# A change to a kernel

A Trainium2 kernel in Tile. Each change is traced through the code before it is run; then its result is given, and at the end why.

## The inputs

From the reference program:

~~~python
D_MODEL = 1024
BATCH = 1
SEQ = 512
DEPTH = 2
N_MEM = 256
BLOCK_Q = 128
MIX_WIDTH = D_MODEL
MEM_WIDTH = D_MODEL // 4
MAIN_WIDTH = MIX_WIDTH - MEM_WIDTH
MEM_HEADS = 4
MEM_DIM = MEM_WIDTH // MEM_HEADS
MLA_V = 64
MLA_HEADS = MAIN_WIDTH // MLA_V
MLA_NOPE = 64
MLA_ROPE = 32
MLA_QK = MLA_NOPE + MLA_ROPE
Q_LORA = 384
KV_LORA = 256
ROPE_THETA = 10000.0
MAX_POS_OFFSET = 4096
FOX_DIM = 64
FOX_HEADS = MAIN_WIDTH // FOX_DIM
EPS = 1e-6
N_A = (DEPTH + 1) // 2
N_B = DEPTH // 2
A_IN = Q_LORA + KV_LORA + MLA_ROPE + MEM_WIDTH + MIX_WIDTH
B_IN = 3 * MAIN_WIDTH + FOX_HEADS + MEM_WIDTH + MIX_WIDTH
CHUNK = 64
HGRN_BLOCK = 16
SB_BLOCK = 128
N_EVEN = (DEPTH + 1) // 2
N_ODD = DEPTH // 2
A_HEADS = 4
A_DK = 128
A_DV = 128
A_QK = A_HEADS * A_DK
A_V = A_HEADS * A_DV
B_HEADS = 4
B_HD = 128
B_WIDTH = B_HEADS * B_HD
P_EVEN = 2 * A_QK + 2 * A_V + 3 * B_WIDTH
MIX_EVEN = A_V + B_WIDTH
C_HEADS = 8
C_DQK = 64
C_DV = 128
C_QK = C_HEADS * C_DQK
C_V = C_HEADS * C_DV
def setup_inputs(seed=0):
    out = dict(first_inputs(seed))
    for name, value in second_inputs(seed + 1).items():
        if name != "x":
            out[name + "_2"] = value
    return out
def setup_inputs(seed=0):
    import zlib
    import numpy as np
    out = dict(_drawn_inputs(seed))
    spreads = {}
    factors = {'norm_pre': 2.839,
     'norm_post': 4.898,
     'mem_norm': 8.0,
     'q_norm_a': 6.825,
     'kv_norm_a': 4.431,
     'ada_b_2': 2.892,
     'norm_mix_g_2': 8.0,
     'norm_ffn_g_2': 8.0,
     'hgrn_norm_g_2': 8.0,
     'odd_conv_b_2': 64.0,
     'odd_norm_g_2': 64.0,
     'ffn_conv_b_2': 21.402,
     'final_g_2': 8.195,
     'odd_conv_w_2': 5.505}
    for name, (base, spread) in spreads.items():
        noise = np.random.default_rng([zlib.crc32(name.encode()), seed]).standard_normal(out[name].shape)
        drawn = base * np.exp(spread * noise) if base else spread * noise
        out[name] = jnp.asarray(drawn.astype(out[name].dtype))
    for name, factor in factors.items():
        out[name] = (out[name] * factor).astype(out[name].dtype)
    return out
~~~

## The kernel

This version passes the check below. Parts that the changes do not touch are left out, as marked.

~~~python
from contextlib import ExitStack
import numpy as np
import concourse.bass as bass
import concourse.tile as tile
from concourse import mybir
F32 = mybir.dt.float32
F32R = mybir.dt.float32r
BF16 = mybir.dt.bfloat16
I32 = mybir.dt.int32
U8 = mybir.dt.uint8
AF = mybir.ActivationFunctionType
ALU = mybir.AluOpType
AX = mybir.AxisListType
PSUM = bass.MemoryType.PSUM
S = 512
D = 1024
# ... lines 17 to 22 stand in the diff
    out = np.zeros((w.shape[0], len(idx)), w.dtype)
    at = idx >= 0
    out[:, at] = w[:, idx[at]]
    return out
UNIT = 1024
def _units(kt, c, by_token):
    if kt * c <= UNIT:
        return [(0, kt, 0, c)]
# ... lines 31 to 34 left out
def _chunk(w, by_token=False):
    k, c = w.shape
    w = w.reshape(k // 128, 128, c).transpose(1, 0, 2)
    return np.concatenate([np.ascontiguousarray(w[:, k0:k1, c0:c1]).ravel()
                           for k0, k1, c0, c1 in _units(k // 128, c, by_token)])
# ... lines 40 to 87 left out
SQ4 = [_r(256 * i, 256 * i + 256) for i in range(4)]
# ... lines 89 to 93 left out
    def add(name, a):
        VOFF[name] = (sum(p.shape[1] for p in parts), a.shape[1])
        parts.append(a.astype(a.dtype))
# ... lines 97 to 151 left out
def _pack(i):
# ... lines 153 to 170 left out
    put("w_even_out", f("even_w_out_2")[0], SQ4)
    put("w_odd", f("odd_w_in_2")[0], _plan_odd(), (1, 4, 7, 10))
    put("w_odd_out", f("odd_w_out_2")[0], SQ4)
    for l in range(2):
        put(f"w_fin{l}", f("ffn_w_in_2")[l], _plan_ffn_in())
        w = f("ffn_w_out_2")[l]
        a[f"w_fout{l}"] = np.concatenate(
            [_chunk(w[128 * g0:128 * g1, 256 * n:256 * n + 256]) for g0, g1 in FFN_GROUPS for n in range(4)])
        w = f("ada_w_2")[l]
        a[f"w_ada{l}"] = np.concatenate(
            [_chunk(w[128 * k:128 * k + 128, 512 * n:512 * n + 512]) for n in range(12) for k in range(KT)])
    return a
class _Emit:
    def __init__(self, ctx, tc, ap):
        self.tc, self.nc, self.ap = tc, tc.nc, ap
        P = lambda name, bufs, **k: ctx.enter_context(tc.tile_pool(name=name, bufs=bufs, **k))
        self.cst = P("cst", 1)
        self.wst = P("wst", 3)
        self.whl = P("whl", 3)
        self.quad = P("quad", 11)
        self.ph = P("ph", 6)
        self.hd = P("hd", 6)
        self.vp = P("vp", 2)
        self.adap = P("adap", 1)
        self.tmp = P("tmp", 4)
        self.sm = P("sm", 4)
        self.fillers, self.late = [], 1000
        self.ps_acc = P("ps_acc", 2, space=PSUM)
        self.ps_sc = P("ps_sc", 2, space=PSUM)
        self.ps_tr = P("ps_tr", 2, space=PSUM)
        self.ps_o = P("ps_o", 2, space=PSUM)
    def q(self, dt=F32):
        return self.quad.tile([128, 4, S], dt, name="quad", tag="quad")
    def pairs(self):
        while True:
            t = self.q(F32R)
            yield t[:, 0], t[:, 1]
            yield t[:, 2], t[:, 3]
    def p2(self, dt=F32):
        return self.ph.tile([128, S], dt, name="ph", tag="ph")
    def h(self, dt=F32):
        return self.hd.tile([128, S], dt, name="hd", tag="hd")
    def tm(self, dt=F32):
        return self.tmp.tile([128, S], dt, name="tmp", tag="tmp")
    def s(self, n):
        return self.sm.tile([128, n], F32, name="sm", tag=f"sm{n}")
    def acc(self):
        return self.ps_acc.tile([128, S], F32, name="acc", tag="acc")
    def v(self, name, k=None):
        o, n = VOFF[name]
        return self.vecs[:, o:o + n] if k is None else self.vecs[:, o + k:o + k + 1]
    def fill(self, n=1):
        for _ in range(n):
            if self.fillers:
                with self.tc.high_priority(offset=-self.late):
                    self.fillers.pop(0)()
    def act_set(self, name):
        self.tc.keep_in_program_order(self.nc.scalar.preload_act_table_set(name))
    def split(self, src, out):
        hi, lo = out
        self.nc.scalar.copy(hi, src)
        self.nc.vector.tensor_tensor(lo, src, hi.bitcast(F32), op=ALU.subtract)
        return hi, lo
    def weights(self, name, off, kt, c, by_token=False):
        nc = self.nc
        units = _units(kt, c, by_token)
        got = {}
        def load(u):
            k0, k1, c0, c1 = units[u]
            kn, cn = k1 - k0, c1 - c0
            o = off + sum(128 * (b - a) * (e - d) for a, b, d, e in units[:u])
            view = lambda t: t[:, :kn * cn].rearrange("p (k c) -> p k c", c=cn)
            st = self.wst.tile([128, UNIT], F32, name="wst", tag="wst")
            d = self.ap[name]
            nc.sync.dma_start(st[:, :kn * cn], bass.AP(tensor=d.tensor, offset=d.offset + o,
                                                       ap=[[kn * cn, 128], [1, kn * cn]]))
            hi = self.whl.tile([128, UNIT], F32R, name="whi", tag="whi")
            lo = self.whl.tile([128, UNIT], F32R, name="wlo", tag="wlo")
            nc.scalar.copy(hi[:, :kn * cn], st[:, :kn * cn])
            nc.vector.tensor_tensor(lo[:, :kn * cn], st[:, :kn * cn], hi[:, :kn * cn].bitcast(F32), op=ALU.subtract)
            return view(hi), view(lo)
        def get(k, c0, n):
            for u, (k0, k1, a, b) in enumerate(units):
                if k0 <= k < k1 and a <= c0 < b:
                    if u not in got:
                        got[u] = load(u)
                    hi, lo = got[u]
                    return hi[:, k - k0, c0 - a:c0 - a + n], lo[:, k - k0, c0 - a:c0 - a + n]
        return get, c
    def mm3(self, out, lh, ll, rh, rl, start, stop):
        mm = self.nc.tensor.matmul
        mm(out, lh, rh, start=start, stop=False)
        mm(out, lh, rl, start=False, stop=False)
        mm(out, ll, rh, start=False, stop=stop)
    def chunks(self, name, plan, kt):
        off = 0
        for c in plan:
# ... lines 268 to 305 stand in the diff
        nc.vector.tensor_reduce(nm, ps[:, :n], axis=AX.X, op=ALU.max, negate=True)
        P = self.tmp.tile([128, S], F32, name="P", tag="tmp")[:, :n]
        sm = self.s(1)
        nc.scalar.activation(P, ps[:, :n], AF.Exp, bias=nm, accum_out=sm)
        rs = self.s(1)
        nc.vector.reciprocal(rs, sm)
        nc.vector.tensor_scalar(P, P, rs, None, op0=ALU.mult)
        tr = self.ps_tr.tile([128, S], F32, name="tr", tag="tr")
# ... lines 314 to 327 left out
            ps = self.ps_sc.tile([128, S], F32, name="sc", tag="sc")
# ... lines 329 to 345 left out
        Y[j] = self.split(gate, next(self.ynew))
# ... lines 347 to 354 left out
                    ps = self.ps_sc.tile([128, S], F32, name="sc", tag="sc")
# ... lines 356 to 361 left out
    def setup(self):
        nc, cst, ap = self.nc, self.cst, self.ap
# ... lines 364 to 385 left out
        self.negones = cst.tile([128, 128], F32, name="negones")
        nc.vector.memset(self.negones, -1.0)
        self.one = cst.tile([128, 1], F32, name="one")
# ... lines 389 to 391 left out
        self.mod = []
        self.km, self.vm = [], []
    def rope_tables(self):
# ... lines 395 to 397 left out
        nc.scalar.dma_start(pi_, bass.AP(tensor=p.tensor, offset=p.offset, ap=[[0, 128], [1, S]]))
# ... lines 399 to 406 left out
        for i in range(2):
            m, ph, phn = (self.rope_c[:, c:c + 1] for c in (2 * i, 2 * i + 1, 4 + i))
# ... lines 409 to 416 left out
            nc.vector.tensor_scalar(ang, ang, ph, float(np.float32(3.1415925)), op0=ALU.add, op1=ALU.min)
            nc.vector.tensor_scalar(ang, ang, float(np.float32(-3.1415925)), None, op0=ALU.max)
            t = self.p2()
            nc.scalar.activation(t, ang, AF.Sin)
            out.append(t)
        self.rope = out
    def mem_kv(self):
# ... lines 424 to 430 stand in the diff
            hi, lo = mh[:, k], ml[:, k]
# ... lines 432 to 444 stand in the diff
        vm = self.cst.tile([128, 2, 256], F32, name=f"vm{l}")
        self.km.append(km)
        self.vm.append(vm)
        def ev_k(i, ps):
            nc.vector.tensor_tensor(km[:, i], ps, self.rm, op=ALU.mult)
        def ev_v(i, ps):
            nc.scalar.activation(vm[:, i], ps, AF.Copy, scale=self.rmT[:, i:i + 1])
        self.gemm_t(self.weights(f"w_mem{l}", 0, KT, 256), self.M, ev_k, n=256)
        self.gemm_n(self.weights(f"w_mem{l}", KT * 128 * 256, KT, 256, True), self.M, ev_v, nt=2)
    def modulations(self):
        nc = self.nc
        self.cs = self.cst.tile([128, KT], F32, name="cs")
        nc.scalar.activation(self.cs, self.v("c"), AF.Silu)
        ps = self.ps_o.tile([128, S], F32, name="adaps", tag="o")
        for l in range(2):
            m = self.cst.tile([128, 48], F32, name=f"mod{l}")
            self.mod.append(m)
            for n in range(12):
                self.fillers.append(lambda l=l, n=n: self.ada(l, n, ps[:, 64 * l:64 * l + 48]))
            self.fillers.append(lambda l=l, m=m: nc.vector.tensor_tensor(
                m, ps[:, 64 * l:64 * l + 48], self.v(f"ada_b{l}"), op=ALU.add))
    def ada(self, l, n, ps):
        nc = self.nc
        acc = self.adap.tile([128, S], F32, name="ada_acc", tag="ada_acc")
        for k in range(KT):
            st = self.adap.tile([128, S], F32, name="ada_st", tag="ada_st", bufs=2)
            d = self.ap[f"w_ada{l}"]
            nc.sync.dma_start(st, bass.AP(tensor=d.tensor, offset=d.offset + (KT * n + k) * 128 * S,
                                            ap=[[S, 128], [1, S]]))
            c = self.cs[:, k:k + 1]
            if k == 0:
                nc.vector.tensor_scalar(acc, st, c, None, op0=ALU.mult)
            else:
                nc.vector.scalar_tensor_tensor(acc, st, c, acc, op0=ALU.mult, op1=ALU.add)
# ... lines 479 to 498 stand in the diff
            self.nc.vector.scalar_tensor_tensor(o, ps, scale, self.r, op0=ALU.mult, op1=ALU.mult)
            return o
        return ev
    def gates(self, name, offs, X):
        G = [self.q(), self.q()]
        G = [G[k // 4][:, k % 4] for k in range(KT)]
        for n, o in enumerate(offs):
            def ev(i, ps):
                g = G[2 * n + i]
                self.nc.vector.tensor_tensor(g, ps, self.r, op=ALU.mult)
                self.nc.scalar.activation(g, g, AF.Silu)
# ... lines 510 to 537 stand in the diff
        nc.vector.tensor_tensor(self.r2, self.r, self.r, op=ALU.mult)
        offs = [o for o, _ in self.chunks("w_in0", _plan_in0(), KT)]
        W = lambda i: self.weights("w_in0", offs[i], KT, 256)
        new = self.pairs()
        CQ, CK = [], []
        ssq, ssk = self.sumsq(), self.sumsq()
        def low(dst, ss, gain):
            def ev(ps):
                g = self.v(gain, len(dst))
                hi, lo = next(new)
                nc.scalar.activation(hi, ps, AF.Copy, scale=g)
                nc.vector.scalar_tensor_tensor(lo, ps, g, hi.bitcast(F32), op0=ALU.mult, op1=ALU.subtract)
                ss.add(ps)
                dst.append((hi, lo))
# ... lines 552 to 567 left out
        qm = []
        evm = self.scaled(0.125)
        self.gemm_t(W(3), X, lambda i, ps: qm.append(evm(ps)))
        eq = self.low_rank(ssq.total(), "q_norm", 384)
        fq = self.tm()
        nc.vector.scalar_tensor_tensor(fq, eq, 96.0 ** -0.5, self.r, op0=ALU.mult, op1=ALU.mult)
        FQ = [self.p2() for e in range(2)]
# ... lines 575 to 577 left out
            nc.vector.tensor_copy(FQ[e][b:b + 64], fq[b:b + 64])
        ek = self.low_rank(ssk.total(), "kv_norm", 256)
# ... lines 580 to 586 stand in the diff
                nc.scalar.activation(V[i][:, 384 * g:384 * g + 384], ps, AF.Copy, scale=fkT[:, i:i + 1])
            self.gemm_n(self.weights("w_vup", o, 2, c, True), CK, ev_v)
        G = self.gates("w_in0", offs[4:], X)
        Y, self.ynew = [None] * KT, self.pairs()
        self.act_set(LN_EXP)
        self.mem_attention(0, qm, G, Y)
        oq = [o for o, _ in self.chunks("w_qup", _plan_qup(), 3)]
        ok = [o for o, _ in self.chunks("w_kup", _plan_kup(), 2)]
        for j in range(6):
            Q = []
            def ev_q(i, ps):
                q = self.h()
                nc.vector.tensor_tensor(q, ps, FQ[i], op=ALU.mult)
                Q.append(q)
            kb = KB[j % 2]
            def ev_k(i, ps):
                nc.vector.tensor_tensor(kb[0:64, 0], ps[0:64], fk[0:64], op=ALU.mult)
                nc.vector.tensor_tensor(kb[64:128, 1], ps[64:128], fk[64:128], op=ALU.mult)
            self.gemm_t(self.weights("w_qup", oq[j], 3, 256), CQ, ev_q)
            self.gemm_t(self.weights("w_kup", ok[j], 2, 128), CK, ev_k)
            PTs = [self.causal_scores(Q[e], kb[:, e]) for e in range(2)]
# ... lines 608 to 614 stand in the diff
    def log_sigmoid(self, z, out):
        nc = self.nc
        nc.scalar.activation(out, z, AF.Abs)
# ... lines 618 to 631 stand in the diff
            z, l, F, o = self.tm(), self.tm(), self.tm(), self.tm()
            nc.vector.tensor_tensor(z, ps, self.r, op=ALU.mult)
# ... lines 634 to 637 left out
            for dst, a in ((LF, 0), (RF, 64)):
                nc.vector.memset(dst[64 - a:128 - a].bitcast(F32), -1.0 if a == 0 else 1.0)
                hi = self.tm(F32R)
                nc.vector.tensor_copy(hi[a:a + 64], F[a:a + 64])
                nc.vector.tensor_copy(dst[a:a + 32], hi[a:a + 32].bitcast(F32))
# ... lines 643 to 656 stand in the diff
        self.mem_attention(1, qm, G, Y)
        evk = self.scaled(1.0)
        for j in range(6):
            QK = []
            self.gemm_t(W(9 + j), X, lambda i, ps: QK.append((evm if i == 0 else evk)(ps)))
            PTs = []
            for e in range(2):
                lf = self.h(F32R)
                nc.vector.tensor_scalar(lf, LF.bitcast(F32), self.hot[:, 2 * j + e:2 * j + e + 1], None, op0=ALU.mult)
                r = slice(64 * e, 64 * e + 64)
                PTs.append(self.causal_scores(QK[0][r], QK[1][r], (lf, RF)))
# ... lines 668 to 704 stand in the diff
        junk = self.tm()
        i = 0
        for ps in ps_list:
            for u in range(ps.shape[1]):
                nc.scalar.activation(junk[:, 128 * i:128 * i + 128], ps[:, u, :128], AF.Square, accum_out=ss[:, i:i + 1])
                i += 1
        if rd is not None:
            nc.vector.tensor_tensor(ss, ss, rd, op=ALU.mult)
# ... lines 713 to 715 left out
        nc.gpsimd.tensor_tensor(c, ss, self.mhalf, op=ALU.pow)
        if rd is not None:
            nc.vector.tensor_tensor(c, c, rd, op=ALU.mult)
        on = self.tm().rearrange("p (i d) -> p i d", d=128)
        i = 0
        for ps in ps_list:
# ... lines 722 to 724 left out
            i += u
        tr = self.ps_tr.tile([128, S], F32, name="tr", tag="tr")
# ... lines 727 to 733 stand in the diff
        lb, om = self.cst.tile([128, 4], F32, name="lb"), self.cst.tile([128, 4], F32, name="om")
        z = self.v("lb")
        e, c = self.s(4), self.s(4)
        nc.vector.tensor_tensor(e, z, z, op=ALU.subtract)
        nc.scalar.activation(e, e, AF.Exp)
        nc.vector.reciprocal(c, e)
# ... lines 740 to 746 stand in the diff
        Y, self.ynew = [None] * KT, self.pairs()
# ... lines 748 to 760 stand in the diff
                def ev(i, ps):
                    if i == 0:
                        nc.scalar.activation(f, ps, AF.Sigmoid)
                        nc.scalar.activation(k, ps, AF.Sigmoid, scale=-1.0)
                        nc.vector.tensor_scalar(f, f, om[:, h:h + 1], lb[:, h:h + 1], op0=ALU.mult, op1=ALU.add)
                        nc.vector.tensor_scalar(k, k, om[:, h:h + 1], None, op0=ALU.mult)
                    else:
                        nc.scalar.copy(q, ps)
                        nc.vector.tensor_tensor(qf, ps, f, op=ALU.mult)
# ... lines 770 to 772 left out
        for p in range(2):
            V = self.vp.tile([128, 2, 768], F32, name="V", tag="V").rearrange("p a b -> p (a b)")
            V = V[:, :1024].rearrange("p (a b) -> p a b", b=256)
            self.gemm_n(W(8 + 3 * p), X, lambda i, ps: nc.scalar.copy(V[:, i], ps))
            for u in range(2):
                h = 2 * p + u
                q, k = (self.h() for _ in range(2))
                def ev(i, ps):
                    if i == 0:
                        nc.scalar.activation(q, ps, AF.Copy, scale=128.0 ** -0.5)
                    else:
# ... lines 784 to 790 stand in the diff
        Sd, So = St[:, :512].rearrange("p (j t) -> p j t", t=128), St[:, 512:1280]
        nc.gpsimd.memset(Sd, 0.0)
        tot = f
        for l in range(-1, 9):
            a = q if l < 0 else qf
            if l >= 1:
# ... lines 797 to 803 left out
                if l < 8:
                    nt = self.tm()[:, :nb]
                    nc.vector.tensor_tensor(nt, tv[:, :, 0], tv[:, :, 1], op=ALU.mult)
                    tot = nt
            ps = self.ps_sc.tile([128, S], F32, name="sc", tag="sc")
# ... lines 809 to 825 left out
        off = {0: 0, 1: 384, 2: 640}
# ... lines 827 to 831 left out
        tr = self.head_norm([po], None)
        yt = self.tm()
        nc.vector.scalar_tensor_tensor(yt, tr, self.v("hgrn_g", h), gate, op0=ALU.mult, op1=ALU.mult)
        Y[h] = self.split(yt, next(self.ynew))
    def stick_head(self, h, q, k, V, Y):
# ... lines 837 to 840 left out
        for j in reversed(range(4)):
            a = 128 * j
            d = slice(a, a + 128)
            ps = self.ps_sc.tile([128, S], F32, name="sc", tag="sc")
# ... lines 845 to 851 left out
            for m in range(3, j, -1):
                nc.tensor.matmul(ps[:, 128 * m:], self.negones, L[:, m, 128 * m:], start=False, stop=False,
# ... lines 854 to 857 left out
        for j in range(4):
            nc.tensor.matmul(po[:, 128 * j:], V[:, j], A[:, j, 128 * j:], start=j == 0, stop=j == 3)
# ... lines 860 to 868 stand in the diff
        g = slice(32, 40)
        a = self.p2()
        M = self.p2()
        aT = self.cst.tile([128, 4, 8], F32, name="aT")
        en = self.cst.tile([128, 4, 8], F32, name="en")
        nhot = self.cst.tile([128, 8], F32, name="nhot")
        nc.vector.tensor_scalar(nhot, self.hot[:, 0:8], -1.0, None, op0=ALU.mult)
        def ev_gate(i, ps):
# ... lines 877 to 885 left out
            nc.vector.tensor_tensor(a[g], ig[g], F[g], op=ALU.subtract)
# ... lines 887 to 889 left out
            for t in range(4):
                for u, w in ((0, a), (1, F)):
# ... lines 892 to 898 stand in the diff
            V = V[:, :1032].rearrange("p (a u b) -> p a u b", u=2, b=129)
# ... lines 900 to 906 stand in the diff
                nc.scalar.activation(o, ps, AF.Sigmoid)
                O.append(o)
            def ev_qk(i, ps):
                c = p + 4 * i
                y = self.h()
                nc.scalar.activation(y, ps, AF.Identity, bias=self.v("ocb", c), scale=self.v("ocw3", c))
                for s in range(1, 4):
                    nc.vector.scalar_tensor_tensor(y[:, s:], ps[:, :S - s], self.v(f"ocw{3 - s}", c), y[:, s:],
# ... lines 915 to 926 stand in the diff
        pm = self.ps_tr.tile([128, S], F32, name="tr", tag="tr")
        nc.tensor.matmul(pm, nhot[g, h:h + 1].to_broadcast([8, 128]), M[g], start=True, stop=True)
        E = self.tm()
# ... lines 930 to 935 left out
            ps = self.ps_sc.tile([128, S], F32, name="sc", tag="sc")
# ... lines 937 to 943 left out
        for u in range(2):
            po = self.ps_sc.tile([128, 2, 129], F32, name="sc", tag="sc")
            for i in range(2):
                tt = 2 * u + i
                for j in range(tt + 1):
                    nc.tensor.matmul(po[:, i], Wt[:, j, 128 * tt:128 * tt + 128], V[:, j], start=j == 0, stop=j == tt)
            nc.scalar.activation(dd[:, 2 * u:2 * u + 2], po[:, :, 128], AF.Abs)
            pieces.append(po)
        nc.vector.tensor_tensor(dd, dd, en[:, :, h], op=ALU.max)
        rd = self.s(4)
        nc.vector.reciprocal(rd, dd)
        tr = self.head_norm(pieces, None, rd)
# ... lines 956 to 1009 stand in the diff
    e.rope_tables()
    e.modulations()
    e.act_set(LN_EXP)
# ... lines 1013 to 1023 stand in the diff
    import concourse.bacc as bacc
# ... lines 1025 to 1027 left out
    ap["out"] = nc.dram_tensor("out_0_dram", (128, KT, S), F32, kind="ExternalOutput").ap()
# ... lines 1029 to 1038 left out
~~~

## The check

Each version is built for the chip and then run in the instruction-level simulator with its race detector on. The run must end, and the outputs must be finite and agree with the reference within bounds. A version can fail by a data race, a semaphore race, a deadlock, NaN or inf, wrong values, a read of memory that it has not written, or a refusal by the build. The simulator fills memory that was never written with NaN and refuses most reads of bytes that still belong to an earlier tile. Tile gives a tile its slot at its first write; tiles of one tag take their slots in the order in which the code first writes them, while other ready work may be reordered; a deadlock over slots is found when the kernel is built.

## Change 1, to the kernel above

~~~diff
--- before.py
+++ after.py
@@ -17,6 +17,8 @@
 KT = D // 128
 EPS = 1e-6
 NEG = -1e30
+FULL = slice(0, S)
+HALVES = (slice(0, 256), slice(256, 512))
 LN_EXP = "natural_log_exp_and_others"
 def _cols(w, idx):
     idx = np.asarray(idx)
@@ -268,38 +270,76 @@
             c = c if isinstance(c, int) else len(c)
             yield off, c
             off += kt * 128 * c
+    def tile_t(self, ps, get, c0, X, sp=FULL):
+        kt = len(X)
+        for k, (xh, xl) in enumerate(X):
+            wh, wl = get(k, c0, 128)
+            self.mm3(ps, wh, wl, xh[:, sp], xl[:, sp], k == 0, k == kt - 1)
+    def tile_n(self, ps, get, c, X, i):
+        kt = len(X)
+        t = slice(128 * i, 128 * i + 128)
+        for k, (xh, xl) in enumerate(X):
+            wh, wl = get(k, 0, c)
+            self.mm3(ps, xh[:, t], xl[:, t], wh, wl, k == 0, k == kt - 1)
     def gemm_t(self, w, X, evac, n=S):
         get, c = w
-        kt = len(X)
         for i in range(c // 128):
             ps = self.acc()
-            for k, (xh, xl) in enumerate(X):
-                wh, wl = get(k, 128 * i, 128)
-                self.mm3(ps[:, :n], wh, wl, xh[:, :n], xl[:, :n], k == 0, k == kt - 1)
+            self.tile_t(ps[:, :n], get, 128 * i, X, slice(0, n))
             evac(i, ps[:, :n])
     def gemm_n(self, w, X, evac, nt=4):
         get, c = w
-        kt = len(X)
         for i in range(nt):
             ps = self.acc()
-            for k, (xh, xl) in enumerate(X):
-                t = slice(128 * i, 128 * i + 128)
-                wh, wl = get(k, 0, c)
-                self.mm3(ps[:, :c], xh[:, t], xl[:, t], wh, wl, k == 0, k == kt - 1)
+            self.tile_n(ps[:, :c], get, c, X, i)
             evac(i, ps[:, :c])
-    def sumsq(self, n=S):
-        return _SumSq(self, n)
+    def gemm_first(self, X, n, ts):
+        tiles = []
+        for u, ((get, c), evac) in enumerate(ts):
+            for i in range(2):
+                if n is None and u == 0:
+                    ps = self.acc()
+                else:
+                    ps = self.ps_sc.tile([128, S], F32, name="sc", tag="sc")
+                tiles.append((ps, get, i, evac))
+        for h, sp in enumerate(HALVES):
+            if n is not None:
+                (get, c), evac = n
+                for i in (2 * h, 2 * h + 1):
+                    ps = self.acc()
+                    self.tile_n(ps[:, :c], get, c, X, i)
+                    evac(i, ps[:, :c])
+            for ps, get, i, evac in tiles:
+                self.tile_t(ps[:, sp], get, 128 * i, X, sp)
+        for ps, get, i, evac in tiles:
+            evac(i, ps)
+    def gemm_last(self, name, off, kt, X, evac, after):
+        W = lambda i: self.weights(name, off + i * kt * 128 * 128, kt, 128)[0]
+        last = 3
+        for i in range(KT - last):
+            ps = self.acc()
+            self.tile_t(ps, W(i), 0, X)
+            evac(i, ps, FULL)
+        ws = {i: W(i) for i in range(KT - last, KT)}
+        for sp in HALVES:
+            for i in ws:
+                ps = self.acc()
+                self.tile_t(ps[:, :256], ws[i], 0, X, sp)
+                evac(i, ps[:, :256], sp)
+            after(sp)
+    def sumsq(self, pe=False):
+        return _SumSq(self, pe)
     def rstd(self, ss, dim, n=S, out=None):
         r = out if out is not None else self.tm()[:, :n]
         self.nc.scalar.activation(r, ss, AF.Ln, bias=self.eps, scale=-1.0 / dim)
         self.nc.scalar.activation(r, r, AF.Exp, scale=-0.5)
         return r
-    def columns(self, row, nt, out):
+    def columns(self, row, tiles, out):
         ps = self.ps_o.tile([128, S], F32, name="colps", tag="o")
-        for i in range(nt):
+        for i in tiles:
             self.nc.tensor.matmul(ps[:, i:i + 1], row[0:1, 128 * i:128 * i + 128], self.one[0:1],
                                   start=True, stop=True)
-        self.nc.vector.tensor_copy(out, ps[:, :nt])
+        self.nc.vector.tensor_copy(out[:, tiles[0]:tiles[-1] + 1], ps[:, tiles[0]:tiles[-1] + 1])
     def softmax_pt(self, PT, tt, ps, n):
         nc = self.nc
         nm = self.s(1)
@@ -424,7 +464,7 @@
         nc, n = self.nc, 256
         mt = self.q().rearrange("p q t -> p (q t)").rearrange("p (k t) -> p k t", t=n)
         nc.sync.dma_start(mt, self.ap["memT"])
-        ss = self.sumsq(n)
+        ss = self.sumsq()
         M = []
         mh, ml = (self.q(F32R).rearrange("p q t -> p (q t)").rearrange("p (k t) -> p k t", t=n) for _ in range(2))
         for k in range(KT):
@@ -432,13 +472,13 @@
             g = self.v("mem_norm", k)
             nc.scalar.activation(hi, mt[:, k], AF.Copy, scale=g)
             nc.vector.scalar_tensor_tensor(lo, mt[:, k], g, hi.bitcast(F32), op0=ALU.mult, op1=ALU.subtract)
-            ss.add(mt[:, k])
+            ss.add(mt[:, k], slice(0, n))
             M.append((hi, lo))
         self.M = M
         self.rm = self.cst.tile([128, n], F32, name="rm")
-        self.rstd(ss.total(), D, n, self.rm)
+        self.rstd(ss.total(slice(0, n)), D, n, self.rm)
         self.rmT = self.cst.tile([128, 2], F32, name="rmT")
-        self.columns(self.rm, 2, self.rmT)
+        self.columns(self.rm, range(2), self.rmT)
     def mem_layer(self, l):
         nc = self.nc
         km = self.cst.tile([128, 2, 256], F32, name=f"km{l}")
@@ -479,20 +519,11 @@
         for i in range(4):
             nc.tensor.matmul(ps[:, 4 * n + i:4 * n + i + 1], acc[:, 128 * i:128 * i + 128], self.one, start=True, stop=True)
     def pre_norm(self, l):
-        nc = self.nc
-        ss = self.sumsq()
-        X = []
-        new = self.pairs()
+        n = _PreNorm(self, l)
         for k in range(KT):
-            g = self.v(f"norm_pre{l}", k)
-            hi, lo = next(new)
-            nc.scalar.activation(hi, self.x[:, k], AF.Copy, scale=g)
-            nc.vector.scalar_tensor_tensor(lo, self.x[:, k], g, hi.bitcast(F32), op0=ALU.mult, op1=ALU.subtract)
-            ss.add(self.x[:, k])
-            X.append((hi, lo))
-        self.r = self.p2()
-        self.rstd(ss.total(), D, S, self.r)
-        return X
+            n.add(k, FULL)
+        n.run(FULL)
+        return n.X
     def scaled(self, scale=1.0):
         def ev(ps):
             o = self.h()
@@ -510,28 +541,30 @@
             self.gemm_t(self.weights(name, o, KT, 256), X, ev)
             self.fill()
         return G
-    def out_first(self, l, Y):
+    def out_first(self, l, Y, nxt):
         nc = self.nc
         ss = self.sumsq()
         R = [self.q(), self.q()]
         R = [R[k // 4][:, k % 4] for k in range(KT)]
-        for n, (o, c) in enumerate(self.chunks(f"w_out{l}", SQ4, KT)):
-            def ev(i, ps):
-                nc.scalar.copy(R[2 * n + i], ps)
-                ss.add(ps)
-            self.gemm_t(self.weights(f"w_out{l}", o, KT, 256), Y, ev)
-        r = self.rstd(ss.total(), D)
-        for k in range(KT):
-            nc.vector.tensor_tensor(R[k], R[k], r, op=ALU.mult)
-            nc.vector.scalar_tensor_tensor(self.x[:, k], R[k], self.v(f"norm_post{l}", k), self.x[:, k],
-                                           op0=ALU.mult, op1=ALU.add)
+        def ev(i, ps, sp):
+            nc.scalar.activation(R[i][:, sp], ps, AF.Copy, scale=self.v(f"norm_post{l}", i))
+            ss.add(ps, sp)
+        def after(sp):
+            r = self.rstd(ss.total(sp), D, 256)
+            for k in range(KT):
+                e = nc.gpsimd if k % 2 else nc.vector
+                e.tensor_tensor(R[k][:, sp], R[k][:, sp], r, op=ALU.mult)
+                nc.vector.tensor_tensor(self.x[:, k, sp], R[k][:, sp], self.x[:, k, sp], op=ALU.add)
+                nxt.add(k, sp)
+            nxt.run(sp)
+        self.gemm_last(f"w_out{l}", 0, KT, Y, ev, after)
     def low_rank(self, ss, gains, dim):
         nc = self.nc
         f = self.tm()
         nc.vector.tensor_tensor(f, ss, self.r2, op=ALU.mult)
         self.rstd(f, dim, S, f)
         return f
-    def block_a(self):
+    def block_a(self, nxt):
         nc = self.nc
         X = self.pre_norm(0)
         self.r2 = self.p2()
@@ -580,7 +613,7 @@
         fk = self.p2()
         nc.vector.tensor_tensor(fk, ek, self.r, op=ALU.mult)
         fkT = self.cst.tile([128, 4], F32, name="fkT")
-        self.columns(fk, 4, fkT)
+        self.columns(fk, range(4), fkT)
         V = self.values()
         for g, (o, c) in enumerate(self.chunks("w_vup", _plan_vup(), 2)):
             def ev_v(i, ps):
@@ -608,7 +641,7 @@
             po = self.pv_pair(PTs, [V[s][:, 128 * j:128 * j + 128] for s in range(4)], 4)
             self.gated(po, G[j], Y, j)
             self.fill()
-        self.out_first(0, Y)
+        self.out_first(0, Y, nxt)
     def values(self):
         t = [self.vp.tile([128, 2, 768], F32, name="V", tag="V") for _ in range(2)]
         return [t[i // 2][:, i % 2] for i in range(4)]
@@ -618,14 +651,22 @@
         nc.scalar.activation(out, out, AF.Exp, scale=-1.0)
         nc.scalar.activation(out, out, AF.Ln, bias=self.one[:out.shape[0]] if out.shape[0] == 128 else 1.0)
         nc.vector.scalar_tensor_tensor(out, z, 0.0, out, op0=ALU.min, op1=ALU.subtract)
-    def block_b(self):
-        nc = self.nc
-        X = self.pre_norm(1)
+    def block_b(self, pre, nxt):
+        nc = self.nc
+        X = pre.X
         plan = _plan_in1()
         offs = [o for o, _ in self.chunks("w_in1", plan, KT)]
         W = lambda i: self.weights("w_in1", offs[i], KT, len(plan[i]), i in (1, 2, 3))
-        rT = self.cst.tile([128, 4], F32, name="rT")
-        self.columns(self.r, 4, rT)
+        V = self.values()
+        def ev_v(g):
+            def ev(i, ps):
+                nc.scalar.activation(V[i][:, 256 * g:256 * g + 256], ps, AF.Copy, scale=pre.rT[:, i:i + 1])
+            return ev
+        qm = []
+        evm = self.scaled(0.125)
+        self.gemm_first(X, (W(1), ev_v(0)), [(W(4), lambda i, ps: qm.append(evm(ps)))])
+        self.gemm_n(W(2), X, ev_v(1))
+        self.gemm_n(W(3), X, ev_v(2))
         LF = self.p2(F32R)
         RF = self.p2(F32R)
         def ev_f(i, ps):
@@ -643,14 +684,6 @@
                 nc.vector.tensor_tensor(dst[a + 32:a + 64], F[a + 32:a + 64], hi[a + 32:a + 64].bitcast(F32),
                                         op=ALU.subtract)
         self.gemm_t(W(0), X, ev_f)
-        V = self.values()
-        for g in range(3):
-            def ev_v(i, ps):
-                nc.scalar.activation(V[i][:, 256 * g:256 * g + 256], ps, AF.Copy, scale=rT[:, i:i + 1])
-            self.gemm_n(W(1 + g), X, ev_v)
-        qm = []
-        evm = self.scaled(0.125)
-        self.gemm_t(W(4), X, lambda i, ps: qm.append(evm(ps)))
         G = self.gates("w_in1", offs[5:9], X)
         Y, self.ynew = [None] * KT, self.pairs()
         self.act_set(LN_EXP)
@@ -668,37 +701,20 @@
             po = self.pv_pair(PTs, [V[s][:, 128 * j:128 * j + 128] for s in range(4)], 4)
             self.gated(po, G[j], Y, j)
             self.fill()
-        self.out_first(1, Y)
-    def modulate(self, l, which):
-        nc = self.nc
-        g = self.v(f"{which}_g{l}")
-        b = 0 if which == "mix" else 24
-        mod = self.mod[l]
-        G = self.s(8)
-        nc.vector.scalar_tensor_tensor(G, mod[:, b + 8:b + 16], 1.0, g, op0=ALU.add, op1=ALU.mult)
-        ss = self.sumsq()
-        for k in range(KT):
-            ss.add(self.x[:, k])
-        r = self.rstd(ss.total(), D)
-        X = []
-        new = self.pairs()
-        for k in range(KT):
-            u = self.tm()
-            nc.vector.tensor_tensor(u, self.x[:, k], r, op=ALU.mult)
-            nc.vector.tensor_scalar(u, u, G[:, k:k + 1], mod[:, b + k:b + k + 1], op0=ALU.mult, op1=ALU.add)
-            X.append(self.split(u, next(new)))
-        return X
-    def residual(self, l, which, name, base, Y, kt):
+        self.out_first(1, Y, nxt)
+    def residual(self, l, which, name, base, Y, kt, nxt=None):
         b = 16 if which == "mix" else 40
-        off = base
-        for c in range(4):
-            def ev(i, ps):
-                k = 2 * c + i
-                self.nc.vector.scalar_tensor_tensor(self.x[:, k], ps, self.mod[l][:, b + k:b + k + 1], self.x[:, k],
-                                                    op0=ALU.mult, op1=ALU.add)
-            self.gemm_t(self.weights(name, off, kt, 256), Y, ev)
-            off += kt * 128 * 256
-        return off
+        def ev(k, ps, sp=FULL):
+            self.nc.vector.scalar_tensor_tensor(self.x[:, k, sp], ps, self.mod[l][:, b + k:b + k + 1],
+                                                self.x[:, k, sp], op0=ALU.mult, op1=ALU.add)
+            if nxt is not None:
+                nxt.add(k, sp)
+        if nxt is None:
+            for k in range(KT):
+                self.gemm_t(self.weights(name, base + k * kt * 128 * 128, kt, 128), Y, lambda i, ps: ev(k, ps))
+        else:
+            self.gemm_last(name, base, kt, Y, ev, nxt.run)
+        return base + kt * 128 * 1024
     def head_norm(self, ps_list, cols, rd=None):
         nc = self.nc
         ss = self.s(4)
@@ -727,7 +743,7 @@
         for i in range(4):
             nc.tensor.transpose(tr[:, 128 * i:128 * i + 128], on[:, i], self.ident)
         return tr
-    def even(self):
+    def even(self, pre, nxt):
         nc = self.nc
         self.mhalf = self.cst.tile([128, 4], F32, name="mhalf")
         nc.vector.memset(self.mhalf, -0.5)
@@ -740,7 +756,7 @@
         nc.vector.tensor_tensor(c, c, e, op=ALU.mult)
         nc.vector.tensor_tensor(lb, c, c, op=ALU.subtract)
         nc.vector.tensor_scalar(om, lb, -1.0, 1.0, op0=ALU.mult, op1=ALU.add)
-        X = self.modulate(0, "mix")
+        X = pre.X
         plan = _plan_even()
         offs = [o for o, _ in self.chunks("w_even", plan, KT)]
         W = lambda i: self.weights("w_even", offs[i], KT, 256, i in (0, 4, 8, 11))
@@ -748,13 +764,17 @@
         for p in range(2):
             V = self.vp.tile([128, 2, 768], F32, name="V", tag="V").rearrange("p a b -> p (a b)")
             V = V[:, :1024].rearrange("p (a b) -> p a b", b=256)
-            self.gemm_n(W(4 * p), X, lambda i, ps: nc.scalar.copy(V[:, i], ps))
             G = []
             def ev_g(i, ps):
                 g = self.h()
                 nc.scalar.activation(g, ps, AF.Silu)
                 G.append(g)
-            self.gemm_t(W(4 * p + 1), X, ev_g)
+            ev_v = lambda i, ps: nc.scalar.copy(V[:, i], ps)
+            if p == 0:
+                self.gemm_first(X, (W(0), ev_v), [(W(1), ev_g)])
+            else:
+                self.gemm_n(W(4), X, ev_v)
+                self.gemm_t(W(5), X, ev_g)
             for u in range(2):
                 h = 2 * p + u
                 f, k, q, qf = (self.h() for _ in range(4))
@@ -784,7 +804,7 @@
                         nc.scalar.copy(k, ps)
                 self.gemm_t(W(9 + 3 * p + u), X, ev)
                 self.stick_head(h, q, k, V[:, :, 128 * u:128 * u + 128], Y)
-        self.residual(0, "mix", "w_even_out", 0, Y, KT)
+        self.residual(0, "mix", "w_even_out", 0, Y, KT, nxt)
     def hgrn_head(self, h, q, qf, k, f, V, gate, Y):
         nc = self.nc
         St = self.q().rearrange("p a b -> p (a b)")
@@ -860,9 +880,9 @@
         yt = self.tm()
         nc.scalar.copy(yt, po)
         Y[4 + h] = self.split(yt, next(self.ynew))
-    def odd(self):
-        nc = self.nc
-        X = self.modulate(1, "mix")
+    def odd(self, pre, nxt):
+        nc = self.nc
+        X = pre.X
         plan = _plan_odd()
         offs = [o for o, _ in self.chunks("w_odd", plan, KT)]
         W = lambda i: self.weights("w_odd", offs[i], KT, len(plan[i]), i in (1, 4, 7, 10))
@@ -892,7 +912,6 @@
                     nc.tensor.matmul(pc[:, u, t], w[g, 128 * t:128 * t + 128], self.ident[g, g], start=True, stop=True)
             nc.vector.tensor_copy(aT, pc[:, 0])
             nc.scalar.activation(en, pc[:, 1], AF.Exp, scale=-1.0)
-        self.gemm_t(W(0), X, ev_gate)
         Y, self.ynew = [None] * KT, self.pairs()
         for p in range(4):
             V = self.vp.tile([128, 2, 768], F32, name="V", tag="V").rearrange("p a b -> p (a b)")
@@ -900,7 +919,6 @@
             nc.vector.memset(V[:, :, :, 128:129], 1.0)
             def ev_v(i, ps):
                 nc.scalar.copy(V[:, i, :, :128], ps.rearrange("p (u d) -> p u d", d=128))
-            self.gemm_n(W(1 + 3 * p), X, ev_v)
             O, QK = [], []
             def ev_o(i, ps):
                 o = self.h()
@@ -915,12 +933,17 @@
                                                    op0=ALU.mult, op1=ALU.add)
                 nc.scalar.activation(y, y, AF.Silu)
                 QK.append(y)
-            self.gemm_t(W(2 + 3 * p), X, ev_o)
+            if p == 0:
+                self.gemm_first(X, (W(1), ev_v), [(W(2), ev_o)])
+                self.gemm_t(W(0), X, ev_gate)
+            else:
+                self.gemm_n(W(1 + 3 * p), X, ev_v)
+                self.gemm_t(W(2 + 3 * p), X, ev_o)
             self.gemm_t(W(3 + 3 * p), X, ev_qk)
             for u in range(2):
                 self.mlstm_head(2 * p + u, QK[0][64 * u:64 * u + 64], QK[1][64 * u:64 * u + 64], V[:, :, u], O[u],
                                 a, M, aT, en, nhot, Y)
-        self.residual(1, "mix", "w_odd_out", 0, Y, KT)
+        self.residual(1, "mix", "w_odd_out", 0, Y, KT, nxt)
     def mlstm_head(self, h, q, k, V, og, a, M, aT, en, nhot, Y):
         nc = self.nc
         g = slice(32, 40)
@@ -956,54 +979,121 @@
         yt = self.tm()
         nc.vector.scalar_tensor_tensor(yt, tr, self.v("odd_g", h), og, op0=ALU.mult, op1=ALU.mult)
         Y[h] = self.split(yt, next(self.ynew))
-    def ffn(self, l):
-        nc = self.nc
-        X = self.modulate(l, "ffn")
+    def ffn(self, l, pre, nxt):
+        nc = self.nc
+        X = pre.X
         base = 0
+        def pair(j, U, new):
+            y = self.tm()
+            def ev(i, ps):
+                if i == 0:
+                    nc.scalar.activation(y, ps, AF.Identity, bias=self.v(f"fcb{l}", j), scale=self.v(f"fcw{l}2", j))
+                    for s in (1, 2):
+                        nc.vector.scalar_tensor_tensor(y[:, s:], ps[:, :S - s], self.v(f"fcw{l}{2 - s}", j), y[:, s:],
+                                                       op0=ALU.mult, op1=ALU.add)
+                    nc.scalar.activation(y, y, AF.Gelu_apprx_tanh)
+                else:
+                    nc.vector.tensor_tensor(y, y, ps, op=ALU.mult)
+                    U.append(self.split(y, next(new)))
+            return self.weights(f"w_fin{l}", j * KT * 128 * 256, KT, 256), ev
         for g0, g1 in FFN_GROUPS:
-            U = []
-            new = self.pairs()
-            for j in range(g0, g1):
-                y = self.tm()
-                def ev(i, ps):
-                    if i == 0:
-                        nc.scalar.activation(y, ps, AF.Identity, bias=self.v(f"fcb{l}", j), scale=self.v(f"fcw{l}2", j))
-                        for s in (1, 2):
-                            nc.vector.scalar_tensor_tensor(y[:, s:], ps[:, :S - s], self.v(f"fcw{l}{2 - s}", j),
-                                                           y[:, s:], op0=ALU.mult, op1=ALU.add)
-                        nc.scalar.activation(y, y, AF.Gelu_apprx_tanh)
-                    else:
-                        nc.vector.tensor_tensor(y, y, ps, op=ALU.mult)
-                        U.append(self.split(y, next(new)))
-                self.gemm_t(self.weights(f"w_fin{l}", j * KT * 128 * 256, KT, 256), X, ev)
+            U, new = [], self.pairs()
+            if g0 == 0:
+                self.gemm_first(X, None, [pair(j, U, new) for j in range(2)])
+            for j in range(g0 + 2 if g0 == 0 else g0, g1):
+                w, ev = pair(j, U, new)
+                self.gemm_t(w, X, ev)
                 self.fill()
-            base = self.residual(l, "ffn", f"w_fout{l}", base, U, g1 - g0)
-    def final(self):
-        nc = self.nc
-        ss = self.sumsq()
+            base = self.residual(l, "ffn", f"w_fout{l}", base, U, g1 - g0, nxt if g1 == 22 else None)
+class _SumSq:
+    def __init__(self, e, pe):
+        self.e, self.pe, self.acc, self.ps, self.n = e, pe, None, {}, {}
+    def add(self, src, sp=FULL):
+        e, nc, key = self.e, self.e.nc, (sp.start, sp.stop)
+        n = sp.stop - sp.start
+        first = key not in self.n and (0, S) not in self.n
+        self.n[key] = self.n.get(key, 0) + 1
+        if self.pe:
+            q = e.tm()[:, :n]
+            nc.scalar.activation(q, src, AF.Square)
+            if first:
+                self.ps[key] = e.ps_tr.tile([128, S], F32, name="tr", tag="tr")[:, :n]
+            nc.tensor.matmul(self.ps[key], e.negones, q, start=first, stop=self.n[key] == KT)
+            return
+        if self.acc is None:
+            self.acc = e.tmp.tile([128, S], F32, name="ssacc", tag="ssacc", bufs=1)
+        if first:
+            nc.scalar.activation(self.acc[:, sp], src, AF.Square)
+        else:
+            q = e.tm()[:, :n]
+            nc.scalar.activation(q, src, AF.Square)
+            nc.vector.tensor_tensor(self.acc[:, sp], self.acc[:, sp], q, op=ALU.add)
+    def total(self, sp=FULL):
+        if self.pe:
+            return self.ps[sp.start, sp.stop]
+        n = sp.stop - sp.start
+        ps = self.e.ps_tr.tile([128, S], F32, name="tr", tag="tr")
+        self.e.nc.tensor.matmul(ps[:, :n], self.e.negones, self.acc[:, sp], start=True, stop=True)
+        return ps[:, :n]
+class _Next:
+    def __init__(self, e, pe=False):
+        self.e, self.X, self.new, self.pe, self.ss = e, [], e.pairs(), pe, None
+    def operand(self, k):
+        if k == len(self.X):
+            self.X.append(next(self.new))
+        return self.X[k]
+    def square(self, k, sp):
+        if self.ss is None:
+            self.ss = self.e.sumsq(self.pe)
+        self.ss.add(self.e.x[:, k, sp], sp)
+    def add(self, k, sp):
+        self.square(k, sp)
+class _PreNorm(_Next):
+    def __init__(self, e, l):
+        super().__init__(e)
+        self.l, self.rT = l, None
+    def add(self, k, sp):
+        e, nc, g = self.e, self.e.nc, self.e.v(f"norm_pre{self.l}", k)
+        hi, lo = self.operand(k)
+        x = e.x[:, k, sp]
+        nc.scalar.activation(hi[:, sp], x, AF.Copy, scale=g)
+        nc.vector.scalar_tensor_tensor(lo[:, sp], x, g, hi[:, sp].bitcast(F32), op0=ALU.mult, op1=ALU.subtract)
+    def run(self, sp):
+        e = self.e
         for k in range(KT):
-            ss.add(self.x[:, k])
-        r = self.rstd(ss.total(), D)
+            self.square(k, sp)
+        if self.rT is None:
+            e.r = e.p2()
+            self.rT = e.cst.tile([128, 4], F32, name=f"rT{self.l}")
+        e.rstd(self.ss.total(sp), D, sp.stop - sp.start, e.r[:, sp])
+        e.columns(e.r, range(sp.start // 128, sp.stop // 128), self.rT)
+class _Modulated(_Next):
+    def __init__(self, e, l, which, pe=False):
+        super().__init__(e, pe)
+        self.l, self.which, self.G = l, which, None
+    def run(self, sp):
+        e, nc = self.e, self.e.nc
+        b = 0 if self.which == "mix" else 24
+        mod, n = e.mod[self.l], sp.stop - sp.start
+        if self.G is None:
+            self.G = e.s(8)
+            nc.vector.scalar_tensor_tensor(self.G, mod[:, b + 8:b + 16], 1.0, e.v(f"{self.which}_g{self.l}"),
+                                           op0=ALU.add, op1=ALU.mult)
+        r = e.rstd(self.ss.total(sp), D, n)
         for k in range(KT):
-            y = self.tm()
-            nc.vector.scalar_tensor_tensor(y, self.x[:, k], self.v("final_g", k), r, op0=ALU.mult, op1=ALU.mult)
-            nc.sync.dma_start(self.ap["out"][:, k], y)
-class _SumSq:
-    def __init__(self, e, n):
-        self.e, self.n, self.acc = e, n, None
-    def add(self, src):
-        e, nc = self.e, self.e.nc
-        if self.acc is None:
-            self.acc = e.tmp.tile([128, S], F32, name="ssacc", tag="ssacc", bufs=1)[:, :self.n]
-            nc.scalar.activation(self.acc, src, AF.Square)
-        else:
-            q = e.tm()[:, :self.n]
-            nc.scalar.activation(q, src, AF.Square)
-            nc.vector.tensor_tensor(self.acc, self.acc, q, op=ALU.add)
-    def total(self):
-        ps = self.e.ps_tr.tile([128, S], F32, name="tr", tag="tr")
-        self.e.nc.tensor.matmul(ps[:, :self.n], self.e.negones, self.acc, start=True, stop=True)
-        return ps[:, :self.n]
+            hi, lo = self.operand(k)
+            u = e.tm()[:, :n]
+            nc.vector.tensor_tensor(u, e.x[:, k, sp], r, op=ALU.mult)
+            nc.vector.tensor_scalar(u, u, self.G[:, k:k + 1], mod[:, b + k:b + k + 1], op0=ALU.mult, op1=ALU.add)
+            e.split(u, (hi[:, sp], lo[:, sp]))
+class _Final(_Next):
+    def run(self, sp):
+        e, n = self.e, sp.stop - sp.start
+        r = e.rstd(self.ss.total(sp), D, n)
+        for k in range(KT):
+            y = e.tm()[:, :n]
+            e.nc.vector.scalar_tensor_tensor(y, e.x[:, k, sp], e.v("final_g", k), r, op0=ALU.mult, op1=ALU.mult)
+            e.nc.sync.dma_start(e.ap["out"][:, k, sp], y)
 def _emit(ctx, tc, ap, stop=None):
     e = _Emit(ctx, tc, ap)
     e.setup()
@@ -1013,11 +1103,14 @@
     e.mem_kv()
     e.mem_layer(0)
     e.mem_layer(1)
-    stages = [("h0", e.block_a), ("h1", e.block_b), ("xm0", e.even),
-              ("xf0", lambda: e.ffn(0)), ("xm1", e.odd), ("xf1", lambda: e.ffn(1)), ("out", e.final)]
+    b, mix0, ffn0 = _PreNorm(e, 1), _Modulated(e, 0, "mix", True), _Modulated(e, 0, "ffn")
+    mix1, ffn1 = _Modulated(e, 1, "mix"), _Modulated(e, 1, "ffn")
+    stages = [("h0", lambda: e.block_a(b)), ("h1", lambda: e.block_b(b, mix0)), ("xm0", lambda: e.even(mix0, ffn0)),
+              ("xf0", lambda: e.ffn(0, ffn0, mix1)), ("xm1", lambda: e.odd(mix1, ffn1)),
+              ("xf1", lambda: e.ffn(1, ffn1, _Final(e)))]
     for name, f in stages:
         f()
-        if name is not None and name == stop and stop != "out":
+        if name == stop:
             tc.nc.sync.dma_start(ap["out"], e.x)
             return
 def _build(arrays, stop=None):
~~~

### Trace

1. The hunks in order, without judgement.
- New constants `FULL` and `HALVES` (columns 0:256 and 256:512).
- `tile_t`/`tile_n` are factored out. `gemm_first` uses tags "acc" and "sc" in halves. `gemm_last` handles outputs 0..4 full width, then 5..7 per half, with 128-wide weight units. `columns` takes a range.
- `mem_kv` passes 0:256 to `_SumSq`.
- `pre_norm` becomes `_PreNorm`. `out_first` applies the gain in its evacuation, works in halves, uses GpSimd on odd k, and calls `nxt.add`/`nxt.run`.
- `block_a` takes `nxt`. `block_b` takes `pre` and moves V and qm.
- `modulate` and `final` become `_Modulated` and `_Final`. `residual` becomes 128-wide.
- `even`, `odd` and `ffn` start with `gemm_first`; `ffn` moves its pair code.
- `_SumSq` gains spans and a PE form on tag "tr"; its SBUF form keeps tag "ssacc", `bufs=1`.
- `_emit` builds `b = _PreNorm(e, 1)` with `pe` False and `mix0` with `pe` True.

2. Weight offsets. Old: a 256-column chunk for kt=8 holds 2048 elements per partition, over UNIT=1024, so it is split. New: `off + i * kt * 128 * 128` with c=128, which is 1024 and one unit. If the split is by columns at 128, the bytes are identical: chunk n starts at 2n·8·128·128. The old `get(k, 128*i, 128)` needed whole 128-column pieces inside a unit, which fits that. The split lines and `FFN_GROUPS` are left out, so this stays a small residue.

3. `gemm_first` banks. With n given: two "sc" tiles, with "acc" for the token tiles. With n None: two "acc" and two "sc". Each half opens its own group at disjoint columns: h=0 runs start..stop over 0:256, then h=1 starts over 256:512. The Trainium skill's PSUM page says `first_mm` clears bits for the whole bank, not data. The first half is already complete, so its values stay. Closed.

4. GpSimd operand: `e.tensor_tensor(R[k][:, sp], R[k][:, sp], r, ...)`. R is quad and r comes from `tm()`, both SBUF. No PSUM operand, so it is legal.

5. Is `mod` written before `_Modulated.run` reads it? There are 26 fillers, 13 per layer. The fills shown before `out_first(1)` are 4+6 in block_a and 4+6 in block_b, 20 in all, at least 13. `ffn(0)` adds 20 before its last residual, so 40 covers 26. Closed.

6. Quad slots (11) at the end of a block: Y 4, R 2, next X 4, total 10. In `ffn`: X 4, last U at most 4, next X 4. The old X dies at the last fin gemm, so later slots can be released. `self.x` is indexed by eight k and its allocation is left out. No cycle is visible here.

7. `_SumSq` in `out_first(0, Y, b)`. Is "ssacc" held twice? The lines:
`self.acc = e.tmp.tile([128, S], F32, name="ssacc", tag="ssacc", bufs=1)`.
The first holder is `ss = self.sumsq()`. `ev(0, ps, FULL)` writes acc with Square, key (0,512). For i=1..4 it adds a q. In half 0, i=5,6,7 have key (0,256); `first` is False because (0,512) is in n, so they add to acc[:, 0:256]. `after(0:256)` calls `ss.total(0:256)`, and rstd gives r in one tmp slot.

8. The same `after` then calls `nxt.add(k, sp)` eight times, which for `_PreNorm` only writes hi/lo. It then calls `nxt.run(0:256)`, which loops `self.square(k, sp)`. At k=0, `self.ss = self.e.sumsq(self.pe)` with pe False; its acc is None, so a second "ssacc" tile is requested and its first write is the Square of x[:, 0, 0:256].
The slot belongs to `ss.acc`. That tile still has accessors ahead in half 1: `ss.add(ps, 256:512)` for i=5,6,7 and `ss.total(256:512)`. The release depends on all of them, so the k=0 Square has no slot until half 1 of `ss` is done.

9. Can half 1 run ahead, since other ready work may be reordered? The passing block_a has `ssq` and `ssk` with one slot. The `ssk` Square waits, but `ssq.total()` needs only ps_tr and `ssq.acc`, and few tmp tiles wait behind it, so the order resolves there.
Here tag "tmp" (4 slots) must be followed. After r of half 0, the code order of first writes is q for k=1,2,3,4,5,6,7 of `nxt.ss` (`q = e.tm()[:, :n]`), then the q's of `ss.add` for i=5,6,7 in half 1. `_PreNorm.run` passes `out=e.r[:, sp]`, so it adds no tmp.

10. By hand, once earlier tmp tiles have drained: q1 takes a slot and its Square of x[:,1] is ready, but `tensor_tensor(self.acc[:, sp], self.acc[:, sp], q)` needs `nxt.ss.acc`, which is unwritten. So q1 is not released. q2, q3 and q4 take the other three slots and are held likewise. q5 finds none. The half-1 q for output 5 comes after q5..q7 in the same tag, so it cannot be first written.
Without it, `ss.acc[:, 256:512] += q` cannot run, `ss.total(256:512)` cannot run, and `ss.acc` is not released.
The cycle: `nxt.ss.acc` → release of `ss.acc` → half-1 q of `ss` → slots of q1..q4 → adds into `nxt.ss.acc`. The half-1 matmuls themselves can run, but their evacuation cannot finish either.

11. Does another schedule avoid it? Seven q's precede in the tag and four slots exist. None of the seven can be freed before `nxt.ss.acc` exists, so the order is forced.

12. The other uses. In `out_first(1, Y, mix0)` the sum of `mix0` has pe True and accumulates in a "tr" tile: one for `ss.total`, one for `ps[(0,256)]`, two slots, no second "ssacc". `residual` has no sum of its own, so `ffn0`, `mix1`, `ffn1` and `_Final` hold "ssacc" alone. `pre_norm(0)` finishes before `ssq` starts. Only the block_a to block_b hand-over holds two with a tmp chain between.

13. Weighing. The residue in step 2 concerns values and would be met only in a run. The slot cycle of steps 8 to 11 is forced on every schedule and is met while the kernel is built, in the first `out_first`. The forecast is a deadlock over slots "ssacc" and "tmp".

Verdict before the run: it deadlocks (chance of passing: 6 in 100).

### Result

The version deadlocked.

~~~text
DeadlockException: Deadlock detected!
Tile ssacc_3152 (needed by I-3153, InstActivation from kernel.py::1026) is waiting for a slot of tag 'ssacc' (without tag= or offset=, a tile's tag is its name) of pool 'tmp' (bufs=1); all of that tag's slots are held by ssacc_2864.
Tile acc_3243 (needed by I-3244, InstMatmult from kernel.py::264) is waiting for a slot of tag 'acc' (without tag= or offset=, a tile's tag is its name) of pool 'ps_acc' (bufs=2); all of that tag's slots are held by acc_3185, acc_3214.
Tile tmp_3166 (needed by I-3167, InstActivation from kernel.py::1029) is waiting for a slot of tag 'tmp' (without tag= or offset=, a tile's tag is its name) of pool 'tmp' (bufs=4); all of that tag's slots are held by tmp_3154, tmp_3157, tmp_3160, tmp_3163.
Tile whi_3409 (needed by I-3411, InstTensorCopy from kernel.py::251) is waiting for a slot of tag 'whi' (without tag= or offset=, a tile's tag is its name) of pool 'whl' (bufs=3); all of that tag's slots are held by whi_3079, whi_3346, whi_3364.
Tile wst_3590 (needed by I-3591, InstDMACopy from kernel.py::247) is waiting for a slot of tag 'wst' (without tag= or offset=, a tile's tag is its name) of pool 'wst' (bufs=3); all of that tag's slots are held by wst_3407, wst_3437, wst_3572.
If the tiles on a line above must be live at the same time, raise bufs= for their tag or give some of them another tag.
  line 1128, in kernel: nc = _build(arrays)
  line 1122, in _build: with tile.TileContext(nc) as tc, ExitStack() as ctx:
~~~

## Trying a fix

Steps 8 to 10 found this: ssacc_3152 is the sum of `b`, ssacc_2864 that of `out_first`, and tmp_3154 to tmp_3163 are q1 to q4, with q5 (tmp_3166) waiting. The sum of `b` must leave "ssacc", as that of `mix0` already does.

~~~diff
--- before.py
+++ after.py
@@ -1105,4 +1105,5 @@
     e.mem_layer(1)
     b, mix0, ffn0 = _PreNorm(e, 1), _Modulated(e, 0, "mix", True), _Modulated(e, 0, "ffn")
+    b.pe = True
     mix1, ffn1 = _Modulated(e, 1, "mix"), _Modulated(e, 1, "ffn")
     stages = [("h0", lambda: e.block_a(b)), ("h1", lambda: e.block_b(b, mix0)), ("xm0", lambda: e.even(mix0, ffn0)),
~~~

`square` makes the sum only at its first call, so it sees `b.pe`. Each q of `b` then feeds a matmul into a "tr" tile and is released without "ssacc". Per half, `ss.total` and this sum need two "tr" tiles, which the two slots hold, and SBUF does not grow. What remains is a fault hidden so far: `gemm_first` keeps four weight units against three "whi" slots, though half 1 of the first weight can run early and free them. Chance of passing: 82 in 100.

The patched version passed the check.

The pass confirms that the cycle goes once the sum of `b` leaves "ssacc", and that no later deadlock over slots was hidden behind it; the patched version was not run on a chip. The patch cures the fault for the check and keeps the halves. It gives up one matmul per half for eight, in place of the adds on VectorE. A separate tag for this sum would be another place to mend only with 2,048 bytes of SBUF a partition freed elsewhere.

## Why change 1 failed

The deciding rule is stated with the check: tiles of one tag are first written in code order. So the second-half squares of `ss` cannot pass the squares of the later sum that wait for a slot. Before the change the same single slot sufficed at this hand-over, because `out_first` called `ss.total()` over the full width before any later norm began its sum.

On a chip. The build stops while the instructions are being ordered, so no program exists and nothing reaches a chip.

The trace in hindsight. Steps 8 to 11 decided it.

Step 10 is false in one clause: "The half-1 matmuls themselves can run". `ps_acc` has two slots, held by `acc_3185` and `acc_3214`, so the matmuls of outputs 5 and 6 can run, while the third tile, `acc_3243` (likely output 7), never gets a slot.

Step 3 counted the PSUM tiles of `gemm_first` but not its weights. In `block_b`, `W(1)` and `W(4)` each hold 2048 elements per partition, so each needs at least two units of `UNIT`, against three "whi" slots. The code first reads them all in half 0 and reads them again in half 1. That is no cycle by itself: the half-1 matmuls on `W(1)` do not need the last unit of `W(4)`, can be ordered ahead of it and free a slot. The patched version, which leaves `gemm_first` as it was, was built and passed.

Step 9's account of `ssq` and `ssk` rested on left-out lines, as did step 2's unit split, and step 6's allocation of `self.x` and its count for the last `U`, which depends on `FFN_GROUPS`. The pass shows that none of these made the patched version fail; it does not show each reading to be right.

To carry over. When a reduction is split into halves and the next stage's reduction starts between them, count both accumulators against their tag's `bufs`. Then check whether temporaries feeding the later one can fill the slots that the earlier one still needs.
